# A change to a kernel

A Trainium2 kernel in Tile. Each change is traced through the code before it is run; then its result is given, and at the end why.

## The inputs

From the reference program:

~~~python
D_MODEL = 2048
BATCH = 1
SEQ = 512
DEPTH = 1
CHUNK = 64
D_MIX = D_MODEL
SB_WIDTH = D_MIX // 2
LRU_WIDTH = D_MIX - SB_WIDTH
SB_HEAD_DIM = 128
SB_HEADS = SB_WIDTH // SB_HEAD_DIM
LRU_BLOCKS = 8
LRU_BLOCK_DIM = LRU_WIDTH // LRU_BLOCKS
CONV_WIDTH = 4
LRU_C = 8.0
Q_BLOCK = 128
EPS = 1e-6
D_IN = 4 * SB_WIDTH + 2 * LRU_WIDTH
kernel_name = "hybrid_stickbreaking_rglru_block"
_drawn_inputs = setup_inputs
def setup_inputs(seed: int = 0) -> dict:
    key = jax.random.key(seed)
    ks = jax.random.split(key, 14)
    L = DEPTH
    x = jax.random.normal(ks[0], (BATCH, SEQ, D_MODEL), jnp.float32)
    norm_gain = 1.0 + 0.02 * jax.random.normal(ks[1], (L, D_MODEL), jnp.float32)
    w_in = jax.random.normal(ks[2], (L, D_MODEL, D_IN), jnp.float32) * D_MODEL ** -0.5
    q_norm_gain = 1.0 + 0.02 * jax.random.normal(ks[3], (L, SB_HEAD_DIM), jnp.float32)
    k_norm_gain = 1.0 + 0.02 * jax.random.normal(ks[4], (L, SB_HEAD_DIM), jnp.float32)
    conv_w = jax.random.normal(ks[5], (L, CONV_WIDTH, LRU_WIDTH), jnp.float32) * CONV_WIDTH ** -0.5
    conv_b = 0.01 * jax.random.normal(ks[6], (L, LRU_WIDTH), jnp.float32)
    lru_w_a = jax.random.normal(ks[7], (L, LRU_BLOCKS, LRU_BLOCK_DIM, LRU_BLOCK_DIM), jnp.float32) * LRU_BLOCK_DIM ** -0.5
    lru_b_a = 0.01 * jax.random.normal(ks[8], (L, LRU_WIDTH), jnp.float32)
    lru_w_x = jax.random.normal(ks[9], (L, LRU_BLOCKS, LRU_BLOCK_DIM, LRU_BLOCK_DIM), jnp.float32) * LRU_BLOCK_DIM ** -0.5
    lru_b_x = 0.01 * jax.random.normal(ks[10], (L, LRU_WIDTH), jnp.float32)
    u = jax.random.uniform(ks[11], (L, LRU_WIDTH), jnp.float32, minval=0.9, maxval=0.999)
    s = u ** (1.0 / LRU_C)
    lru_lambda = jnp.log(s) - jnp.log1p(-s)
    w_out = jax.random.normal(ks[12], (L, D_MIX, D_MODEL), jnp.float32) * D_MIX ** -0.5
    return {"x": x, "norm_gain": norm_gain, "w_in": w_in, "q_norm_gain": q_norm_gain,
            "k_norm_gain": k_norm_gain, "conv_w": conv_w, "conv_b": conv_b,
            "lru_w_a": lru_w_a, "lru_b_a": lru_b_a, "lru_w_x": lru_w_x, "lru_b_x": lru_b_x,
            "lru_lambda": lru_lambda, "w_out": w_out}
def setup_inputs(seed=0):
    import zlib
    import numpy as np
    out = dict(_drawn_inputs(seed))
    spreads = {}
    factors = {'norm_gain': 5.178,
     'q_norm_gain': 8.0,
     'k_norm_gain': 8.0,
     'conv_b': 8.869,
     'lru_b_a': 64.0,
     'lru_b_x': 64.0}
    for name, (base, spread) in spreads.items():
        noise = np.random.default_rng([zlib.crc32(name.encode()), seed]).standard_normal(out[name].shape)
        drawn = base * np.exp(spread * noise) if base else spread * noise
        out[name] = __import__('jax').numpy.asarray(drawn.astype(out[name].dtype))
    for name, factor in factors.items():
        out[name] = (out[name] * factor).astype(out[name].dtype)
    return out
~~~

## The kernel

This version passes the check below.

~~~python
from contextlib import ExitStack
import concourse.bass as bass
import concourse.tile as tile
from concourse import mybir
from concourse.masks import make_identity
from concourse._compat import with_exitstack
F32 = mybir.dt.float32
F32R = mybir.dt.float32r
BF16 = mybir.dt.bfloat16
U32 = mybir.dt.uint32
AF = mybir.ActivationFunctionType
ALU = mybir.AluOpType
AX = mybir.AxisListType
EPS = 1e-6
NEG = -1.0e30
@with_exitstack
def hybrid_block_kernel(ctx: ExitStack, tc: tile.TileContext, x, norm_gain, w_in, q_norm_gain,
                        k_norm_gain, conv_w, conv_b, lru_w_a, lru_b_a, lru_w_x, lru_b_x,
                        lru_lambda, w_out, out):
    nc = tc.nc
    P = 128
    S = 512
    D = 2048
    KT = D // P
    TT = S // P
    KC = 2
    x2 = x[0]
    out2 = out[0]
    w_in_v = w_in[0].rearrange("(kt p) (a s c) -> p kt a s c", p=P, a=3, s=2)
    w_out_v = w_out[0].rearrange("(kt p) n -> p kt n", p=P)
    x_v = x2.rearrange("(tt p) d -> p tt d", p=P)
    const = ctx.enter_context(tc.tile_pool(name="const", bufs=1))
    xy_pool = ctx.enter_context(tc.tile_pool(name="xy", bufs=33))
    raw_pool = ctx.enter_context(tc.tile_pool(name="raw", bufs=4))
    wsp = ctx.enter_context(tc.tile_pool(name="wsp", bufs=4))
    qk_pool = ctx.enter_context(tc.tile_pool(name="qk", bufs=2))
    v_pool = ctx.enter_context(tc.tile_pool(name="v", bufs=2))
    y_pool = ctx.enter_context(tc.tile_pool(name="y", bufs=13))
    sp_pool = ctx.enter_context(tc.tile_pool(name="sp", bufs=1))
    wk = ctx.enter_context(tc.tile_pool(name="wk", bufs=12))
    small = ctx.enter_context(tc.tile_pool(name="small", bufs=2))
    ps_mm = ctx.enter_context(tc.tile_pool(name="ps_mm", bufs=4, space=bass.MemoryType.PSUM))
    ps_z = ctx.enter_context(tc.tile_pool(name="ps_z", bufs=2, space=bass.MemoryType.PSUM))
    ps_a = ctx.enter_context(tc.tile_pool(name="ps_a", bufs=2, space=bass.MemoryType.PSUM))
    def wtile(name):
        return wk.tile([P, 516], F32, tag="wk", name=name)
    nc.scalar.preload_act_table_set("natural_log_exp_and_others")
    ident = const.tile([P, P], F32, name="ident")
    make_identity(nc, ident)
    gain = const.tile([P, KT], F32, name="gain")
    nc.gpsimd.dma_start(gain, norm_gain[0].rearrange("(kt p) -> p kt", p=P))
    qg = const.tile([P, 1], F32, name="qg")
    nc.gpsimd.dma_start(qg, q_norm_gain[0].rearrange("(p o) -> p o", o=1))
    kg = const.tile([P, 1], F32, name="kg")
    nc.gpsimd.dma_start(kg, k_norm_gain[0].rearrange("(p o) -> p o", o=1))
    cw = const.tile([P, 4, 8], F32, name="cw")
    nc.gpsimd.dma_start(cw, conv_w[0].rearrange("w (g p) -> p w g", p=P))
    pv = const.tile([P, 4, 8], F32, name="pv")
    for i, src in enumerate((conv_b, lru_b_a, lru_b_x, lru_lambda)):
        nc.gpsimd.dma_start(pv[:, i, :], src[0].rearrange("(g p) -> p g", p=P))
    epsb = const.tile([P, 1], F32, name="epsb")
    nc.gpsimd.memset(epsb, EPS)
    identb = const.tile([P, P], BF16, name="identb")
    nc.gpsimd.tensor_copy(identb, ident)
    tmpm = const.tile([P, P], F32, name="tmpm")
    nc.gpsimd.memset(tmpm, 0.0)
    nc.gpsimd.affine_select(out=tmpm, in_=tmpm, pattern=[[1, P]], compare_op=ALU.is_gt, fill=NEG,
                            base=0, channel_multiplier=-1)
    maskneg = const.tile([P, P], BF16, name="maskneg")
    nc.gpsimd.tensor_copy(maskneg, tmpm)
    tmpt = const.tile([P, P], F32, name="tmpt")
    nc.gpsimd.memset(tmpt, -1.0)
    nc.gpsimd.affine_select(out=tmpt, in_=tmpt, pattern=[[-1, P]], compare_op=ALU.is_ge, fill=0.0,
                            base=0, channel_multiplier=1)
    negtri = const.tile([P, P], F32R, name="negtri")
    nc.vector.tensor_copy(negtri, tmpt)
    ones = const.tile([P, P], F32, name="ones")
    nc.gpsimd.memset(ones, 1.0)
    onesr = const.tile([P, P], F32R, name="onesr")
    nc.vector.tensor_copy(onesr, ones)
    negones = const.tile([P, P], F32R, name="negones")
    nc.vector.tensor_scalar(out=negones, in0=ones, scalar1=-1.0, scalar2=None, op0=ALU.mult)
    nc.vector.tensor_scalar(out=kg, in0=kg, scalar1=float(P) ** -0.5, scalar2=None, op0=ALU.mult)
    cneg = const.tile([P, 8], F32, name="cneg")
    cpos = const.tile([P, 8], F32, name="cpos")
    lam = pv[:, 3, :]
    la = const.tile([P, 8], F32, name="la")
    lb = const.tile([P, 8], F32, name="lb")
    lc = const.tile([P, 8], F32, name="lc")
    nc.scalar.activation(la, lam, AF.Abs)
    nc.scalar.activation(la, la, AF.Exp, scale=-1.0)
    nc.vector.tensor_scalar(out=lb, in0=la, scalar1=2.0, scalar2=None, op0=ALU.add)
    nc.vector.reciprocal(out=lb, in_=lb)
    nc.vector.tensor_tensor(out=la, in0=la, in1=lb, op=ALU.mult)
    nc.vector.tensor_tensor(out=lb, in0=la, in1=la, op=ALU.mult)
    nc.vector.tensor_scalar(out=lc, in0=lb, scalar1=1.0 / 15, scalar2=1.0 / 13, op0=ALU.mult, op1=ALU.add)
    for k in (11, 9, 7, 5, 3, 1):
        nc.vector.tensor_tensor(out=lc, in0=lc, in1=lb, op=ALU.mult)
        nc.vector.tensor_scalar(out=lc, in0=lc, scalar1=1.0 / k, scalar2=None, op0=ALU.add)
    nc.vector.tensor_tensor(out=lc, in0=lc, in1=la, op=ALU.mult)
    nc.vector.tensor_scalar(out=lb, in0=lam, scalar1=-1.0, scalar2=0.0, op0=ALU.mult, op1=ALU.max)
    nc.vector.scalar_tensor_tensor(out=lc, in0=lc, scalar=2.0, in1=lb, op0=ALU.mult, op1=ALU.add)
    nc.vector.tensor_scalar(out=cneg, in0=lc, scalar1=-8.0, scalar2=None, op0=ALU.mult)
    nc.vector.tensor_scalar(out=cpos, in0=lc, scalar1=8.0, scalar2=None, op0=ALU.mult)
    xh, xl = [], []
    ss = const.tile([P, TT, 8], F32, name="ss")
    def load_x(c):
        t = raw_pool.tile([P, TT, 256], F32, tag="raw", name=f"x{c}")
        step = 128 if c == 0 else 256
        for o in range(0, 256, step):
            nc.sync.dma_start(t[:, :, o:o + step], x_v[:, :, c * 256 + o:c * 256 + o + step])
        return t
    def prep_x(c, xt):
        for j in range(2):
            kt = 2 * c + j
            ps = ps_a.tile([P, 512], F32, tag="a", name=f"xp{kt}")
            for tt in range(TT):
                nc.tensor.transpose(ps[:, tt * P:(tt + 1) * P],
                                    xt[:, tt, j * P:(j + 1) * P], ident)
            h = xy_pool.tile([P, S], F32R, tag="xy", name=f"xh{kt}")
            l = xy_pool.tile([P, S], F32R, tag="xy", name=f"xl{kt}")
            nc.scalar.activation(h, ps, AF.Copy, scale=gain[:, kt:kt + 1])
            nc.vector.scalar_tensor_tensor(out=l, in0=ps, scalar=gain[:, kt:kt + 1], in1=h.bitcast(F32),
                                           op0=ALU.mult, op1=ALU.subtract)
            xh.append(h)
            xl.append(l)
    def square_x(c, xt):
        for tt in range(TT):
            junk = wtile(f"sq{c}_{tt}")
            nc.scalar.activation(junk[:, 0:256], xt[:, tt, :], AF.Square,
                                 accum_out=ss[:, tt, c:c + 1])
    rtok = const.tile([P, TT], F32, name="rtok")
    rbc = const.tile([P, S], F32, name="rbc")
    def prep_rstd():
        nc.vector.tensor_reduce(out=rtok, in_=ss, axis=AX.X, op=ALU.add)
        nc.scalar.activation(rtok, rtok, AF.Ln, scale=1.0 / D, bias=epsb)
        nc.scalar.activation(rtok, rtok, AF.Exp, scale=-0.5)
        ps = ps_a.tile([P, 512], F32, tag="a", name="rps")
        for tt in range(TT):
            dg = small.tile([P, P], F32, tag="dg", name=f"dg{tt}")
            nc.vector.tensor_scalar(out=dg, in0=ident, scalar1=rtok[:, tt:tt + 1], scalar2=None, op0=ALU.mult)
            nc.tensor.matmul(ps[:, tt * P:(tt + 1) * P], lhsT=ones, rhs=dg, start=True, stop=True)
        nc.scalar.copy(rbc, ps)
    def load_w(src, name):
        t = raw_pool.tile([P, KC, 512], F32, tag="raw", name=name)
        if len(src.shape) == 4:
            for s in range(2):
                nc.sync.dma_start(t[:, :, 256 * s:256 * s + 256], src[:, :, s, :])
        else:
            nc.sync.dma_start(t, src)
        return t
    def split_w(raw, j, name):
        h = wsp.tile([P, 512], F32R, tag="wh", name=f"h{name}")
        l = wsp.tile([P, 512], F32R, tag="wl", name=f"l{name}")
        nc.scalar.copy(h, raw[:, j, :])
        nc.vector.tensor_tensor(out=l, in0=raw[:, j, :], in1=h.bitcast(F32), op=ALU.subtract)
        return h, l
    def in_group(a, p, vfirst, name, first=False):
        banks = [ps_mm.tile([P, 512], F32, tag="mm", name=f"{name}b{i}") for i in range(4)]
        NC = KT // KC
        def load(c):
            return load_w(w_in_v[:, KC * c:KC * c + KC, a, :, 256 * p:256 * p + 256], f"{name}r{c}")
        if first:
            xts, raws = [load_x(0)], [load(0)]
            prep_x(0, xts[0])
            xts.append(load_x(1))
            raws.append(load(1))
        for c in range(NC):
            raw = raws[c] if first else load(c)
            hl = [split_w(raw, j, f"{name}_{c}_{j}") for j in range(KC)]
            if first:
                square_x(c, xts[c])
                if c + 1 < NC:
                    prep_x(c + 1, xts[c + 1])
                else:
                    prep_rstd()
                if c + 2 < NC:
                    xts.append(load_x(c + 2))
                    raws.append(load(c + 2))
            for b in range(4):
                for j in range(KC):
                    kt = KC * c + j
                    st, sp = kt == 0, kt == KT - 1
                    wh, wl = hl[j]
                    if vfirst and b < 2:
                        for u in range(2):
                            tt = 2 * b + u
                            o = banks[b][:, u * 256:(u + 1) * 256]
                            ts = slice(tt * P, (tt + 1) * P)
                            s0 = st and u == 0
                            nc.tensor.matmul(o, lhsT=xh[kt][:, ts], rhs=wh[:, 0:256], start=s0, stop=False,
                                             skip_group_check=True)
                            nc.tensor.matmul(o, lhsT=xh[kt][:, ts], rhs=wl[:, 0:256], start=False, stop=False,
                                             skip_group_check=True)
                            nc.tensor.matmul(o, lhsT=xl[kt][:, ts], rhs=wh[:, 0:256], start=False, stop=sp,
                                             skip_group_check=True)
                    else:
                        cs = slice(b * P, (b + 1) * P)
                        nc.tensor.matmul(banks[b], lhsT=wh[:, cs], rhs=xh[kt], start=st, stop=False)
                        nc.tensor.matmul(banks[b], lhsT=wh[:, cs], rhs=xl[kt], start=False, stop=False)
                        nc.tensor.matmul(banks[b], lhsT=wl[:, cs], rhs=xh[kt], start=False, stop=sp)
        return banks
    qks = {}
    def qk_epilogue(bank, which, h):
        n = f"{which}{h}"
        qr = bank
        sq = wtile(f"s{n}")[:, 0:512]
        nc.scalar.activation(sq, qr, AF.Square)
        sqh = sp_pool.tile([P, S], F32R, tag="sqh", name=f"sh{n}")
        sql = sp_pool.tile([P, S], F32R, tag="sql", name=f"sl{n}")
        nc.scalar.copy(sqh, sq)
        nc.vector.tensor_tensor(out=sql, in0=sq, in1=sqh.bitcast(F32), op=ALU.subtract)
        ps = ps_a.tile([P, 512], F32, tag="a", name=f"ss{n}")
        nc.tensor.matmul(ps, lhsT=onesr, rhs=sqh, start=True, stop=False)
        nc.tensor.matmul(ps, lhsT=onesr, rhs=sql, start=False, stop=True)
        nc.scalar.activation(sq, ps, AF.Ln, scale=1.0 / P, bias=epsb)
        nc.scalar.activation(sq, sq, AF.Exp, scale=-0.5)
        g = qg if which == "q" else kg
        nc.vector.scalar_tensor_tensor(out=qr, in0=sq, scalar=g, in1=qr, op0=ALU.mult, op1=ALU.mult)
        hi = qk_pool.tile([P, S], F32R, tag=f"{which}h", name=f"{n}h")
        lo = qk_pool.tile([P, S], F32R, tag=f"{which}l", name=f"{n}l")
        nc.scalar.copy(hi, qr)
        nc.vector.tensor_tensor(out=lo, in0=qr, in1=hi.bitcast(F32), op=ALU.subtract)
        qks[n] = (hi, lo)
    def silu_sig(src, name):
        e = wtile(f"e{name}")[:, 0:512]
        nc.scalar.activation(e, src, AF.Abs)
        nc.scalar.activation(e, e, AF.Exp, scale=-1.0)
        nc.scalar.activation(e, e, AF.Ln, bias=1.0)
        nc.vector.scalar_tensor_tensor(out=e, in0=src, scalar=0.0, in1=e, op0=ALU.min, op1=ALU.subtract)
        nc.scalar.activation(e, e, AF.Exp)
        return e
    def evac(bank, name):
        g = wtile(f"v{name}")[:, 0:512]
        nc.vector.tensor_tensor(out=g, in0=bank, in1=rbc, op=ALU.mult)
        return g
    def silu_gate(g, name):
        e = silu_sig(g, name)
        nc.gpsimd.tensor_tensor(out=g, in0=g, in1=e, op=ALU.mult)
        return g
    ys = [None] * KT
    woff = [0, 512, 896, 1152]
    def attention_weights(h):
        qh, ql = qks[f"q{h}"]
        kh, kl = qks[f"k{h}"]
        wt = sp_pool.tile([P, 1280], F32, tag="w", name=f"w{h}", bufs=2)
        sps = {}
        for kb in (3, 2, 1, 0):
            q0 = 128 * kb
            n = S - q0
            off = 128 if kb == 3 else 0
            nz = n + off
            z = ps_z.tile([P, 512], F32, tag="z", name=f"z{h}_{kb}")
            ks = slice(q0, q0 + P)
            qs = slice(q0 - off, S)
            nc.tensor.matmul(z[:, 0:nz], lhsT=kh[:, ks], rhs=qh[:, qs], start=True, stop=False, skip_group_check=True)
            nc.tensor.matmul(z[:, 0:nz], lhsT=kh[:, ks], rhs=ql[:, qs], start=False, stop=False, skip_group_check=True)
            nc.tensor.matmul(z[:, 0:nz], lhsT=kl[:, ks], rhs=qh[:, qs], start=False, stop=False, skip_group_check=True)
            nc.tensor.matmul(z[:, off:off + P], lhsT=identb, rhs=maskneg, start=False, stop=True,
                             skip_group_check=True)
            zz = z[:, off:nz]
            e = wtile(f"sp{h}_{kb}")[:, 0:n]
            nc.scalar.activation(e, zz, AF.Abs)
            nc.scalar.activation(e, e, AF.Exp, scale=-1.0)
            nc.scalar.activation(e, e, AF.Ln, bias=1.0)
            nc.vector.scalar_tensor_tensor(out=e, in0=zz, scalar=0.0, in1=e, op0=ALU.max, op1=ALU.add)
            sh = sp_pool.tile([P, nz], F32R, tag=f"sh{kb}", name=f"sh{h}_{kb}")
            sl = sp_pool.tile([P, nz], F32R, tag=f"sl{kb}", name=f"sl{h}_{kb}")
            if off:
                nc.gpsimd.memset(sh[:, 0:off].bitcast(F32), 0.0)
                nc.gpsimd.memset(sl[:, 0:off].bitcast(F32), 0.0)
            nc.scalar.copy(sh[:, off:nz], e)
            nc.vector.tensor_tensor(out=sl[:, off:nz], in0=e, in1=sh[:, off:nz].bitcast(F32), op=ALU.subtract)
            sps[kb] = (sh, sl)
            for kb2 in (3, 2, 1, 0):
                if kb2 < kb:
                    continue
                sh2, sl2 = sps[kb2]
                lw = negtri if kb2 == kb else negones
                w2 = sh2.shape[-1]
                o = z[:, nz - w2:nz]
                nc.tensor.matmul(o, lhsT=lw, rhs=sh2, start=False, stop=False, skip_group_check=True)
                nc.tensor.matmul(o, lhsT=lw, rhs=sl2, start=False, stop=(kb2 == kb), skip_group_check=True)
            nc.scalar.activation(wt[:, woff[kb]:woff[kb] + n], zz, AF.Exp)
        return wt
    def attention_values(h, wt, v, gate):
        hp = h % 2
        o = ps_a.tile([P, 512], F32, tag="a", name=f"o{h}")
        for kb in range(4):
            nc.tensor.matmul(o[:, 128 * kb:512], lhsT=v[:, kb, hp * P:(hp + 1) * P],
                             rhs=wt[:, woff[kb]:woff[kb] + S - 128 * kb], start=(kb == 0), stop=(kb == 3),
                             skip_group_check=True)
        y = y_pool.tile([P, S], F32, tag="y", name=f"y{h}")
        nc.vector.tensor_tensor(out=y, in0=o, in1=gate, op=ALU.mult)
        ys[h] = y
    def lru(g, xbank, gbank):
        n = f"l{g}"
        wg = small.tile([P, 2, P], F32, tag="wg", name=f"wg{g}")
        nc.sync.dma_start(wg[:, 0, :], lru_w_a[0, g])
        nc.sync.dma_start(wg[:, 1, :], lru_w_x[0, g])
        xpad = xbank
        xc = wtile(f"xc{n}")[:, 0:512]
        nc.vector.tensor_scalar(out=xc, in0=xpad[:, 0:512], scalar1=cw[:, 0, g:g + 1], scalar2=pv[:, 0, g:g + 1],
                                op0=ALU.mult, op1=ALU.add)
        for i in range(1, 4):
            nc.vector.scalar_tensor_tensor(out=xc, in0=xpad[:, i:i + 512], scalar=cw[:, i, g:g + 1], in1=xc,
                                           op0=ALU.mult, op1=ALU.add)
        gates = []
        for i in range(2):
            ps = ps_a.tile([P, 512], F32, tag="a", name=f"gt{i}{n}")
            nc.tensor.matmul(ps, lhsT=wg[:, i, :], rhs=xc, start=True, stop=True)
            b = pv[:, 1 + i, g:g + 1]
            p = wtile(f"gp{i}{n}")[:, 0:512]
            nc.scalar.activation(p, ps, AF.Identity, bias=b)
            gates.append(silu_sig(p, f"{i}{n}"))
        r, ig = gates
        nc.gpsimd.tensor_tensor(out=ig, in0=ig, in1=xc, op=ALU.mult)
        c_pos, c_neg = cpos[:, g:g + 1], cneg[:, g:g + 1]
        t = wtile(f"t{n}")[:, 0:512]
        q = wtile(f"q{n}")[:, 0:512]
        p = wtile(f"p{n}")[:, 0:512]
        nc.vector.tensor_scalar(out=t, in0=r, scalar1=c_pos, scalar2=None, op0=ALU.mult)
        nc.scalar.activation(q, r, AF.Square, scale=c_pos)
        nc.scalar.activation(r, r, AF.Exp, scale=c_neg)
        nc.vector.scalar_tensor_tensor(out=p, in0=q, scalar=42.0, in1=q, op0=ALU.add, op1=ALU.mult)
        nc.vector.scalar_tensor_tensor(out=p, in0=p, scalar=840.0, in1=q, op0=ALU.add, op1=ALU.mult)
        nc.vector.scalar_tensor_tensor(out=p, in0=p, scalar=5040.0, in1=t, op0=ALU.add, op1=ALU.mult)
        nc.vector.scalar_tensor_tensor(out=p, in0=p, scalar=2.0 / 5040.0, in1=r, op0=ALU.mult, op1=ALU.mult)
        nc.scalar.activation(q, r, AF.Square)
        nc.vector.tensor_scalar(out=q, in0=q, scalar1=-1.0, scalar2=1.0, op0=ALU.mult, op1=ALU.add)
        nc.vector.tensor_scalar(out=t, in0=t, scalar1=0.5, scalar2=None, op0=ALU.is_lt)
        nc.vector.copy_predicated(out=q, mask=t.bitcast(U32), data=p)
        nc.vector.tensor_scalar(out=q, in0=q, scalar1=2.0 ** -62, scalar2=None, op0=ALU.max)
        nc.scalar.activation(q, q, AF.Ln)
        nc.scalar.activation(q, q, AF.Exp, scale=0.5)
        nc.vector.tensor_tensor(out=ig, in0=ig, in1=q, op=ALU.mult)
        y = y_pool.tile([P, S], F32, tag="y", name=f"y{n}")
        nc.vector.tensor_tensor_scan(out=y, data0=r, data1=ig, initial=0.0, op0=ALU.mult, op1=ALU.add)
        gate = silu_gate(gbank, n)
        nc.vector.tensor_tensor(out=y, in0=y, in1=gate, op=ALU.mult)
        ys[8 + g] = y
    def finish_vg(p, banks, wts):
        v = v_pool.tile([P, TT, 256], F32, tag="v", name=f"v{p}")
        for tt in range(TT):
            nc.scalar.activation(v[:, tt, :], banks[tt // 2][:, (tt % 2) * 256:(tt % 2) * 256 + 256], AF.Copy,
                                 scale=rtok[:, tt:tt + 1])
        gs = [evac(banks[2 + i], f"s{2 * p + i}") for i in range(2)]
        gates = [silu_gate(gs[i], f"s{2 * p + i}") for i in range(2)]
        for i in range(2):
            attention_values(2 * p + i, wts[i], v, gates[i])
    yh, yl = {}, {}
    def split_y(ks):
        for k in ks:
            h = xy_pool.tile([P, S], F32R, tag="xy", name=f"yh{k}")
            l = xy_pool.tile([P, S], F32R, tag="xy", name=f"yl{k}")
            nc.scalar.copy(h, ys[k])
            nc.vector.tensor_tensor(out=l, in0=ys[k], in1=h.bitcast(F32), op=ALU.subtract)
            yh[k], yl[k] = h, l
    for p in range(4):
        banks = in_group(0, p, False, f"qk{p}", p == 0)
        banks = [evac(banks[i], f"qk{p}_{i}") for i in range(4)]
        for i in range(2):
            qk_epilogue(banks[i], "q", 2 * p + i)
        for i in range(2):
            qk_epilogue(banks[2 + i], "k", 2 * p + i)
        wts = [attention_weights(2 * p + i) for i in range(2)]
        banks = in_group(2, p, False, f"xg{p}")
        xg = []
        for i in range(2):
            xpad = wtile(f"xpad{p}_{i}")
            nc.gpsimd.memset(xpad[:, 0:3], 0.0)
            nc.vector.tensor_tensor(out=xpad[:, 3:515], in0=banks[i], in1=rbc, op=ALU.mult)
            xg.append(xpad)
        xg += [evac(banks[2 + i], f"gl{p}_{i}") for i in range(2)]
        for i in range(2):
            lru(2 * p + i, xg[i], xg[2 + i])
        banks = in_group(1, p, True, f"vg{p}")
        finish_vg(p, banks, wts)
    split_y(range(16))
    for n in range(4):
        banks = [ps_mm.tile([P, 512], F32, tag="mm", name=f"ob{n}_{i}") for i in range(4)]
        ns = slice(n * 512, (n + 1) * 512)
        for c in range(KT // KC):
            raw = load_w(w_out_v[:, KC * c:KC * c + KC, ns], f"or{n}_{c}")
            hl = [split_w(raw, j, f"o{n}_{c}_{j}") for j in range(KC)]
            for tt in range(TT):
                ts = slice(tt * P, (tt + 1) * P)
                for j in range(KC):
                    kt = KC * c + j
                    st, sp = kt == 0, kt == KT - 1
                    wh, wl = hl[j]
                    nc.tensor.matmul(banks[tt], lhsT=yh[kt][:, ts], rhs=wh, start=st, stop=False)
                    nc.tensor.matmul(banks[tt], lhsT=yh[kt][:, ts], rhs=wl, start=False, stop=False)
                    nc.tensor.matmul(banks[tt], lhsT=yl[kt][:, ts], rhs=wh, start=False, stop=sp)
        for tt in range(TT):
            xr = wtile(f"xr{n}_{tt}")[:, 0:512]
            nc.scalar.dma_start(xr, x2[tt * P:(tt + 1) * P, ns])
            nc.vector.tensor_tensor(out=xr, in0=banks[tt], in1=xr, op=ALU.add)
            nc.sync.dma_start(out2[tt * P:(tt + 1) * P, ns], xr)
_INS = ["x", "norm_gain", "w_in", "q_norm_gain", "k_norm_gain", "conv_w", "conv_b", "lru_w_a", "lru_b_a",
        "lru_w_x", "lru_b_x", "lru_lambda", "w_out"]
_OUTS = [((1, 512, 2048), "float32")]
def kernel(**inputs):
    import numpy as _np
    import concourse.bacc as _bacc
    import concourse.tile as _tile
    from concourse import mybir as _mybir
    from concourse.bass_utils import run_bass_kernel_spmd as _run
    nc = _bacc.Bacc("TRN2", target_bir_lowering=False, num_devices=1)
    arrays, args = {}, []
    for name in _INS:
        a = _np.ascontiguousarray(inputs[name])
        arrays[f"in_{name}_dram"] = a
        args.append(nc.dram_tensor(f"in_{name}_dram", a.shape, _mybir.dt.from_np(a.dtype), kind="ExternalInput").ap())
    for i, (shape, dtype) in enumerate(_OUTS):
        dt = _mybir.dt.from_np(_np.dtype(dtype))
        args.append(nc.dram_tensor(f"out_{i}_dram", shape, dt, kind="ExternalOutput").ap())
    with _tile.TileContext(nc, schedule_with_timeline_sim=True) as tc:
        hybrid_block_kernel(tc, *args)
    r = _run(nc, [arrays], core_ids=[0])
    got = tuple(r.results[0][f"out_{i}_dram"] for i in range(len(_OUTS)))
    return got[0]
~~~

## The check

Each version is built for the chip and then run in the instruction-level simulator with its race detector on. The run must end, and the outputs must be finite and agree with the reference within bounds. A version can fail by a data race, a semaphore race, a deadlock, NaN or inf, wrong values, a read of memory that it has not written, or a refusal by the build. The simulator fills memory that was never written with NaN and refuses most reads of bytes that still belong to an earlier tile. Tile gives a tile its slot at its first write; tiles of one tag take their slots in the order in which the code first writes them, while other ready work may be reordered; a deadlock over slots is found when the kernel is built.

## Change 1, to the kernel above

~~~diff
--- before.py
+++ after.py
@@ -24,6 +24,7 @@
     KT = D // P
     TT = S // P
     KC = 2
+    order = [0, 1, 8, 9, 2, 3, 10, 11, 4, 5, 12, 13, 14, 15, 6, 7]
     x2 = x[0]
     out2 = out[0]
     w_in_v = w_in[0].rearrange("(kt p) (a s c) -> p kt a s c", p=P, a=3, s=2)
@@ -34,16 +35,18 @@
     raw_pool = ctx.enter_context(tc.tile_pool(name="raw", bufs=4))
     wsp = ctx.enter_context(tc.tile_pool(name="wsp", bufs=4))
     qk_pool = ctx.enter_context(tc.tile_pool(name="qk", bufs=2))
-    v_pool = ctx.enter_context(tc.tile_pool(name="v", bufs=2))
-    y_pool = ctx.enter_context(tc.tile_pool(name="y", bufs=13))
+    v_pool = ctx.enter_context(tc.tile_pool(name="v", bufs=1))
+    y_pool = ctx.enter_context(tc.tile_pool(name="y", bufs=4))
     sp_pool = ctx.enter_context(tc.tile_pool(name="sp", bufs=1))
-    wk = ctx.enter_context(tc.tile_pool(name="wk", bufs=12))
+    wk = ctx.enter_context(tc.tile_pool(name="wk", bufs=2))
+    dram = ctx.enter_context(tc.tile_pool(name="dram", bufs=1, space=bass.MemoryType.DRAM))
     small = ctx.enter_context(tc.tile_pool(name="small", bufs=2))
     ps_mm = ctx.enter_context(tc.tile_pool(name="ps_mm", bufs=4, space=bass.MemoryType.PSUM))
     ps_z = ctx.enter_context(tc.tile_pool(name="ps_z", bufs=2, space=bass.MemoryType.PSUM))
     ps_a = ctx.enter_context(tc.tile_pool(name="ps_a", bufs=2, space=bass.MemoryType.PSUM))
-    def wtile(name):
-        return wk.tile([P, 516], F32, tag="wk", name=name)
+    TAGS = {"ev": 8, "ae": 3, "lw": 8, "qn": 2, "se": 2}
+    def wtile(name, tag="ev"):
+        return wk.tile([P, 516], F32, tag=tag, name=name, bufs=TAGS[tag])
     nc.scalar.preload_act_table_set("natural_log_exp_and_others")
     ident = const.tile([P, P], F32, name="ident")
     make_identity(nc, ident)
@@ -62,13 +65,13 @@
     nc.gpsimd.memset(epsb, EPS)
     identb = const.tile([P, P], BF16, name="identb")
     nc.gpsimd.tensor_copy(identb, ident)
-    tmpm = const.tile([P, P], F32, name="tmpm")
+    tmpm = wtile("tmpm", "lw")[:, 0:P]
     nc.gpsimd.memset(tmpm, 0.0)
     nc.gpsimd.affine_select(out=tmpm, in_=tmpm, pattern=[[1, P]], compare_op=ALU.is_gt, fill=NEG,
                             base=0, channel_multiplier=-1)
     maskneg = const.tile([P, P], BF16, name="maskneg")
     nc.gpsimd.tensor_copy(maskneg, tmpm)
-    tmpt = const.tile([P, P], F32, name="tmpt")
+    tmpt = wtile("tmpt", "lw")[:, 0:P]
     nc.gpsimd.memset(tmpt, -1.0)
     nc.gpsimd.affine_select(out=tmpt, in_=tmpt, pattern=[[-1, P]], compare_op=ALU.is_ge, fill=0.0,
                             base=0, channel_multiplier=1)
@@ -126,7 +129,7 @@
             xl.append(l)
     def square_x(c, xt):
         for tt in range(TT):
-            junk = wtile(f"sq{c}_{tt}")
+            junk = wtile(f"sq{c}_{tt}", "lw")
             nc.scalar.activation(junk[:, 0:256], xt[:, tt, :], AF.Square,
                                  accum_out=ss[:, tt, c:c + 1])
     rtok = const.tile([P, TT], F32, name="rtok")
@@ -204,7 +207,7 @@
     def qk_epilogue(bank, which, h):
         n = f"{which}{h}"
         qr = bank
-        sq = wtile(f"s{n}")[:, 0:512]
+        sq = wtile(f"s{n}", "qn")[:, 0:512]
         nc.scalar.activation(sq, qr, AF.Square)
         sqh = sp_pool.tile([P, S], F32R, tag="sqh", name=f"sh{n}")
         sql = sp_pool.tile([P, S], F32R, tag="sql", name=f"sl{n}")
@@ -222,8 +225,8 @@
         nc.scalar.copy(hi, qr)
         nc.vector.tensor_tensor(out=lo, in0=qr, in1=hi.bitcast(F32), op=ALU.subtract)
         qks[n] = (hi, lo)
-    def silu_sig(src, name):
-        e = wtile(f"e{name}")[:, 0:512]
+    def silu_sig(src, name, tag):
+        e = wtile(f"e{name}", tag)[:, 0:512]
         nc.scalar.activation(e, src, AF.Abs)
         nc.scalar.activation(e, e, AF.Exp, scale=-1.0)
         nc.scalar.activation(e, e, AF.Ln, bias=1.0)
@@ -235,10 +238,17 @@
         nc.vector.tensor_tensor(out=g, in0=bank, in1=rbc, op=ALU.mult)
         return g
     def silu_gate(g, name):
-        e = silu_sig(g, name)
+        e = silu_sig(g, name, "se")
         nc.gpsimd.tensor_tensor(out=g, in0=g, in1=e, op=ALU.mult)
         return g
     ys = [None] * KT
+    y_dram = dram.tile([KT, P, S], F32, name="y_dram")
+    SPILL = 12
+    def finish_y(k, y):
+        if order.index(k) < SPILL:
+            nc.sync.dma_start(y_dram[k], y)
+        else:
+            ys[k] = y
     woff = [0, 512, 896, 1152]
     def attention_weights(h):
         qh, ql = qks[f"q{h}"]
@@ -259,7 +269,7 @@
             nc.tensor.matmul(z[:, off:off + P], lhsT=identb, rhs=maskneg, start=False, stop=True,
                              skip_group_check=True)
             zz = z[:, off:nz]
-            e = wtile(f"sp{h}_{kb}")[:, 0:n]
+            e = wtile(f"sp{h}_{kb}", "ae")[:, 0:n]
             nc.scalar.activation(e, zz, AF.Abs)
             nc.scalar.activation(e, e, AF.Exp, scale=-1.0)
             nc.scalar.activation(e, e, AF.Ln, bias=1.0)
@@ -292,14 +302,14 @@
                              skip_group_check=True)
         y = y_pool.tile([P, S], F32, tag="y", name=f"y{h}")
         nc.vector.tensor_tensor(out=y, in0=o, in1=gate, op=ALU.mult)
-        ys[h] = y
+        finish_y(h, y)
     def lru(g, xbank, gbank):
         n = f"l{g}"
         wg = small.tile([P, 2, P], F32, tag="wg", name=f"wg{g}")
         nc.sync.dma_start(wg[:, 0, :], lru_w_a[0, g])
         nc.sync.dma_start(wg[:, 1, :], lru_w_x[0, g])
         xpad = xbank
-        xc = wtile(f"xc{n}")[:, 0:512]
+        xc = wtile(f"xc{n}", "lw")[:, 0:512]
         nc.vector.tensor_scalar(out=xc, in0=xpad[:, 0:512], scalar1=cw[:, 0, g:g + 1], scalar2=pv[:, 0, g:g + 1],
                                 op0=ALU.mult, op1=ALU.add)
         for i in range(1, 4):
@@ -310,15 +320,15 @@
             ps = ps_a.tile([P, 512], F32, tag="a", name=f"gt{i}{n}")
             nc.tensor.matmul(ps, lhsT=wg[:, i, :], rhs=xc, start=True, stop=True)
             b = pv[:, 1 + i, g:g + 1]
-            p = wtile(f"gp{i}{n}")[:, 0:512]
+            p = wtile(f"gp{i}{n}", "lw")[:, 0:512]
             nc.scalar.activation(p, ps, AF.Identity, bias=b)
-            gates.append(silu_sig(p, f"{i}{n}"))
+            gates.append(silu_sig(p, f"{i}{n}", "lw"))
         r, ig = gates
         nc.gpsimd.tensor_tensor(out=ig, in0=ig, in1=xc, op=ALU.mult)
         c_pos, c_neg = cpos[:, g:g + 1], cneg[:, g:g + 1]
-        t = wtile(f"t{n}")[:, 0:512]
-        q = wtile(f"q{n}")[:, 0:512]
-        p = wtile(f"p{n}")[:, 0:512]
+        t = wtile(f"t{n}", "lw")[:, 0:512]
+        q = wtile(f"q{n}", "lw")[:, 0:512]
+        p = wtile(f"p{n}", "lw")[:, 0:512]
         nc.vector.tensor_scalar(out=t, in0=r, scalar1=c_pos, scalar2=None, op0=ALU.mult)
         nc.scalar.activation(q, r, AF.Square, scale=c_pos)
         nc.scalar.activation(r, r, AF.Exp, scale=c_neg)
@@ -338,7 +348,7 @@
         nc.vector.tensor_tensor_scan(out=y, data0=r, data1=ig, initial=0.0, op0=ALU.mult, op1=ALU.add)
         gate = silu_gate(gbank, n)
         nc.vector.tensor_tensor(out=y, in0=y, in1=gate, op=ALU.mult)
-        ys[8 + g] = y
+        finish_y(8 + g, y)
     def finish_vg(p, banks, wts):
         v = v_pool.tile([P, TT, 256], F32, tag="v", name=f"v{p}")
         for tt in range(TT):
@@ -351,6 +361,9 @@
     yh, yl = {}, {}
     def split_y(ks):
         for k in ks:
+            if ys[k] is None:
+                ys[k] = wtile(f"yr{k}")[:, 0:512]
+                nc.sync.dma_start(ys[k], y_dram[k])
             h = xy_pool.tile([P, S], F32R, tag="xy", name=f"yh{k}")
             l = xy_pool.tile([P, S], F32R, tag="xy", name=f"yl{k}")
             nc.scalar.copy(h, ys[k])
@@ -376,18 +389,19 @@
             lru(2 * p + i, xg[i], xg[2 + i])
         banks = in_group(1, p, True, f"vg{p}")
         finish_vg(p, banks, wts)
-    split_y(range(16))
+    split_y(order)
     for n in range(4):
         banks = [ps_mm.tile([P, 512], F32, tag="mm", name=f"ob{n}_{i}") for i in range(4)]
         ns = slice(n * 512, (n + 1) * 512)
         for c in range(KT // KC):
-            raw = load_w(w_out_v[:, KC * c:KC * c + KC, ns], f"or{n}_{c}")
+            k0 = order[KC * c]
+            raw = load_w(w_out_v[:, k0:k0 + KC, ns], f"or{n}_{c}")
             hl = [split_w(raw, j, f"o{n}_{c}_{j}") for j in range(KC)]
             for tt in range(TT):
                 ts = slice(tt * P, (tt + 1) * P)
                 for j in range(KC):
-                    kt = KC * c + j
-                    st, sp = kt == 0, kt == KT - 1
+                    kt = k0 + j
+                    st, sp = KC * c + j == 0, KC * c + j == KT - 1
                     wh, wl = hl[j]
                     nc.tensor.matmul(banks[tt], lhsT=yh[kt][:, ts], rhs=wh, start=st, stop=False)
                     nc.tensor.matmul(banks[tt], lhsT=yh[kt][:, ts], rhs=wl, start=False, stop=False)
~~~

### Trace

1. Hunks in order.
- `order` is added, a list of 16 y indices.
- Pools: `v` bufs 2→1, `y` 13→4, `wk` split into tags ev 8, ae 3, lw 8, qn 2, se 2; a DRAM pool is added.
- `tmpm`, `tmpt` move from `const` to tag lw.
- `junk` goes to lw, `sq` to qn, the `silu_sig` tile takes a tag argument, `silu_gate` uses se.
- `y_dram` [16,128,512], `SPILL = 12`, `finish_y` stores y by `nc.sync.dma_start` or keeps it.
- Attention `e` goes to ae; `attention_values` and `lru` call `finish_y`.
- `xc`, `gp`, gate `e`, `t`, `q`, `p` go to lw.
- `split_y` reloads spilled tiles into tag ev; it runs over `order`.
- The output projection takes `k0 = order[KC * c]`, `kt = k0 + j`, start/stop from `KC * c + j`.

2. SBUF per partition. A wk tile is 516×4 = 2064 B, 2080 padded to 32. Old: wk 12×2080 = 24960, y 13×2048 = 26624, v 2×4096 = 8192, tmpm and tmpt 1024; total 60800. New: wk 23×2080 = 47840, y 4×2048 = 8192, v 4096; total 60128. The footprint falls by 672 B (by 848 unpadded). PSUM pools are untouched at 4+2+2 banks.

3. `order` is a permutation: 0,1,8,9,2,3,10,11,4,5,12,13,14,15,6,7. Pairs at c = 0..7 start at k0 = 0, 8, 2, 10, 4, 12, 14, 6, and `order[2c+1]` equals k0+1 each time. `w_out_v[:, k0:k0+2, ns]` row j therefore meets `yh[k0+j]`. `st` holds at c=0, j=0 and `sp` at c=7, j=1, the first and last matmul of each bank. The Trainium skill, "PSUM — Partial Sum Buffer", wants the clearing flag on the first matmul of a group only; that is kept. Only the fp32 summation order moves.

4. Tag y, 4 slots. Write order: p=0: yl0, yl1 (k 8, 9), y0, y1; p=1: k 10, 11, 2, 3; p=2: k 12, 13, 4, 5; p=3: k 14, 15, 6, 7. Indices below 12 in `order` cover everything through p=2; those tiles are released when `dma_start(y_dram[k], y)` completes. k 14, 15, 6, 7 have indices 12 to 15 and stay: four tiles, four slots, with no y tile after them. Can k 14 get a slot? It takes one freed by a p=2 store, which needs only p=2 work.

5. `y_dram[k]`: written in `finish_y` for the 12 spilled k, read in `split_y` exactly where `ys[k] is None`, the same 12. Each store covers all 128×512 elements. The Trainium skill, "DMA: Bandwidth & Descriptors", warns that a shared queue does not order a read after a write; `y_dram` is a `dram.tile`, so Tile tracks the store-to-load dependency. Operands are F32 on both sides, no cast, SBUF↔DRAM from the sync queue: legal. In `lru` the store follows the final `tensor_tensor(out=y, in0=y, in1=gate)` in trace order, so the gated value is stored.

6. Tag lw, 8 slots. Order: tmpm, tmpt, 32 junk tiles, then per `lru`: xc, gp0, e0 (r), gp1, e1 (ig), t, q, p, which is 8 tiles. tmpm is read by the `maskneg` copy, tmpt by the `negtri` copy; both are fully memset over [:,0:128] first and die early. junk has no reader. Within one `lru`, xc dies at `ig*xc`, gp0 and gp1 at the `scalar_tensor_tensor` of `silu_sig`; even with all eight live they fit. The next `lru` takes slots that the previous one frees without depending on it. No wait cycle on lw.

7. Tags qn, ae, se. `sq` dies at the `scalar_tensor_tensor(out=qr, in0=sq…)` of its own call; attention `e` dies at the `sh`/`sl` split of its own kb; se `e` dies at the gpsimd multiply. Each is released by work that needs no later tile of the tag.

8. Tag ev, 8 slots. Per p: 4 qk evacs, 2 xpad, 2 gl, 2 gs, 10 tiles. Qk evacs die in `qk_epilogue`. When gs0, gs1 are written (9th and 10th), qk evacs 0 and 1 must be free; their release needs qh/ql slots (2 per tag), held by the previous p until its `attention_weights` ends, which precedes. gs dies in `attention_values`, which needs a y slot, supplied by step 4. The chain ends in earlier work.

9. `v` with one slot: v{p} is written after v{p−1} is read by both `attention_values` of p−1. Those need wt{2p−2}, wt{2p−1}, already written; the later wt{2p} waits on them (w has 2 slots), not the reverse. Does the vg bank hold anything v{p−1}'s readers need? They write `ps_a`, not `ps_mm`. `ps_a` tiles are first written in code order: o of p−1, then ss of p, so no later tile takes the slot ahead.

10. Reloads on ev. yr tiles come after p=3's ten ev tiles in write order, 12 of them, then 16 xr tiles. A yr dies when yh and yl are written, which need xy slots: 33 slots, 32 held by xh/xl until the last vg3 matmuls. yh0 takes the spare; yl0 waits for an x release. Could yr tiles starve gs6, gs7? No: gs7 is written before yr0 by tag order, and gs is itself read from vg3 banks after all vg3 matmuls, so by then every xh/xl is released. yr0 needs one slot of eight; p=3's qk evacs, xpad and gl free without any yr. In all 32 yh/yl tiles live at once, within 33.

11. Sync-queue neighbours. A store waiting for y could block weight loads behind it. The y of `lru` p depends on xg banks, whose loads precede in the code; vg loads are not needed for it. A yr load waits on an ev slot and on a store, both earlier work. Tile orders each queue from its schedule of ready instructions, and the first four w_out loads, if issued ahead of yr loads, wait only for raw slots freed by vg3 splits. The `wh`/`wl` tiles for the output follow vg3's in tag order and are released by matmuls that need yh0, yl0 first, matching `split_y(order)`. One residual: w_out loads beyond four raw and four wsp slots depend on those matmuls, hence on yr loads; they get their slot only after that release and so are placed behind the yr loads they need.

12. The kept tiles 14, 15, 6, 7 are split last, and consumed at c = 6, 7. `ys[k]` is set by `finish_y` before `split_y` traces, so no reload of unwritten `y_dram` rows occurs.

13. Weighing. Space shrinks, indices pair up, each tag has enough slots for its live set. The riskiest new access is the reload `nc.sync.dma_start(ys[k], y_dram[k])`, closed by `y_dram = dram.tile(...)` being a tracked tile fully written per k by `finish_y`. A slot deadlock is the next possibility, and steps 4 to 11 found no cycle. The version should pass.

Verdict before the run: it passes the check (chance of passing: 82 in 100).

### Result

The version passed the check.

## Why change 1 passed

A near version deadlocked:

~~~text
DeadlockException: Deadlock detected!
Tile or0_6_6109 (needed by I-6110, InstDMACopy from kernel.py::153) is waiting for a slot of tag 'raw' of pool 'raw' (bufs=4); all of that tag's slots are held by or0_2_5973, or0_3_6007, or0_4_6041, or0_5_6075.
Tile ho0_2_0_5975 (needed by I-5977, InstTensorCopy from kernel.py::158) is waiting for a slot of tag 'wh' of pool 'wsp' (bufs=4); all of that tag's slots are held by ho0_0_0_5907, ho0_0_1_5911, ho0_1_0_5941, ho0_1_1_5945.
Tile yr0_5813 (needed by I-5814, InstDMACopy from kernel.py::366) is waiting for a slot of tag 'y' of pool 'y' (bufs=4); all of that tag's slots are held by y6_5804, y7_5811, yl6_5329, yl7_5386.
[cut]
~~~

From that version to this one:

~~~diff
--- before.py
+++ after.py
@@ -363,5 +363,5 @@
         for k in ks:
             if ys[k] is None:
-                ys[k] = y_pool.tile([P, S], F32, tag="y", name=f"yr{k}")
+                ys[k] = wtile(f"yr{k}")[:, 0:512]
                 nc.sync.dma_start(ys[k], y_dram[k])
             h = xy_pool.tile([P, S], F32R, tag="xy", name=f"yh{k}")
~~~

The place most likely to break is the reload of the 12 spilled tiles in `split_y`. Tag `y` now has `bufs=4`. With `SPILL = 12`, k 14, 15, 6 and 7 stay in SBUF as yl6, yl7, y6 and y7, which fill all four slots. Their only remaining readers write yh/yl tiles of tag `xy`. These come last in `split_y(order)`, and tiles of one tag are first written in code order, as the check states.

The line `ys[k] = wtile(f"yr{k}")[:, 0:512]` puts the reloads on tag `ev` (8 slots). The earlier `ev` tiles (p=3's evacs, xpad and gates) are released without any yr tile.

The near version allocated yr from `y_pool`. The message shows yr0_5813 waiting for a `y` slot held by y6_5804, y7_5811, yl6_5329 and yl7_5386. From the code, those four are released only by yh14 onward, which follow yh0, and yh0 reads yr0. That closes a cycle. The `wh` wait (held by ho0_0_0_5907 and three more) and the `raw` wait likely follow from it, since the first output matmuls need yh0.

The deadlock was found at build, so that version gave no program. The pass is a simulator result; a chip run is not run.

The trace in hindsight. The forecast was right. Steps 4 and 10 decided it: four kept tiles fill the four `y` slots "with no y tile after them", and the yr tiles go on `ev`, which frees without them. The near version's deadlock confirms that this was the real risk. The numbers hold on recount. Step 8 overstated one point: the two gs tiles need any two free `ev` slots, not those of qk evacs 0 and 1; its conclusion stands. Step 13 ranked the `y_dram` read above the slot cycle, but the cycle was the sharper edge. Step 11 rested partly on a guess about how Tile orders the sync queue, and step 5 on DRAM tiles being tracked. The pass shows that neither led to a reported race or a deadlock for this build in the simulator; it does not by itself prove them.

To carry over. When a pool's `bufs` is cut to the number of tiles kept alive to the end, check that no later tile of that tag, such as a reload from DRAM, must be written before the kept tiles' last readers run.
